# A change to a kernel

A Trainium2 kernel in Tile for eight cores. Each change is traced through the code before it is run; then its result is given, and at the end why.

## The inputs

From the reference program:

~~~python
D_MODEL = 1024
BATCH = 1
SEQ = 4096
DEPTH = 1
N_META = 16
N_Q_HEADS = 8
N_KV_HEADS = 2
HEAD_DIM = 64
Q_GROUP = N_Q_HEADS // N_KV_HEADS
ATTN_DIM = N_Q_HEADS * HEAD_DIM
KV_DIM = N_KV_HEADS * HEAD_DIM
WINDOW = 128
BLK = 128
PAD = BLK - N_META
N_BUCKETS = 32
MAX_DISTANCE = 128
CONV_CH = D_MODEL // 2
CONV_W = 3
IN_PROJ = ATTN_DIM + 2 * KV_DIM + 3 * CONV_CH
MIX_DIM = ATTN_DIM + CONV_CH
SPLITS = (ATTN_DIM, ATTN_DIM + KV_DIM, ATTN_DIM + 2 * KV_DIM,
          ATTN_DIM + 2 * KV_DIM + CONV_CH, ATTN_DIM + 2 * KV_DIM + 2 * CONV_CH)
N_GROUPS = 4
EXPERTS_PER_GROUP = 8
N_EXPERTS = N_GROUPS * EXPERTS_PER_GROUP
TOP_K = 2
D_EXPERT = D_MODEL // 2
MOE_BLK = 128
EPS = 1e-6
NEG_INF = -1e30
kernel_name = 'hymba_swa_sink_shortconv_hier_moe'
_drawn_inputs = setup_float32
def setup_float32(seed: int = 0) -> dict:
    key = jax.random.key(0)
    ks = jax.random.split(key, 20)
    f32 = jnp.float32
    def nrm(k, shape, scale):
        return jax.random.normal(k, shape, f32) * scale
    def gain(k, shape):
        return 1.0 + 0.02 * jax.random.normal(k, shape, f32)
    return {
        'x': nrm(ks[0], (BATCH, SEQ, D_MODEL), 1.0),
        'meta_tokens': nrm(ks[1], (N_META, D_MODEL), 1.0),
        'rel_bias': nrm(ks[2], (N_BUCKETS, N_Q_HEADS), 0.2),
        'mix_norm_g': gain(ks[3], (DEPTH, D_MODEL)),
        'w_in': nrm(ks[4], (DEPTH, D_MODEL, IN_PROJ), D_MODEL ** -0.5),
        'q_norm_g': gain(ks[5], (DEPTH, HEAD_DIM)),
        'k_norm_g': gain(ks[6], (DEPTH, HEAD_DIM)),
        'attn_sinks': nrm(ks[7], (DEPTH, N_Q_HEADS), 0.5),
        'conv_w': nrm(ks[8], (DEPTH, CONV_W, CONV_CH), CONV_W ** -0.5),
        'attn_out_norm_g': gain(ks[9], (DEPTH, ATTN_DIM)),
        'conv_out_norm_g': gain(ks[10], (DEPTH, CONV_CH)),
        'w_out': nrm(ks[11], (DEPTH, MIX_DIM, D_MODEL), MIX_DIM ** -0.5),
        'ffn_norm_g': gain(ks[12], (DEPTH, D_MODEL)),
        'w_group_router': nrm(ks[13], (DEPTH, D_MODEL, N_GROUPS), D_MODEL ** -0.5),
        'b_group_router': nrm(ks[14], (DEPTH, N_GROUPS), 0.01),
        'w_expert_router': nrm(ks[15], (DEPTH, D_MODEL, N_GROUPS, EXPERTS_PER_GROUP), D_MODEL ** -0.5),
        'b_expert_router': nrm(ks[16], (DEPTH, N_GROUPS, EXPERTS_PER_GROUP), 0.01),
        'w_gate': nrm(ks[17], (DEPTH, N_EXPERTS, D_MODEL, D_EXPERT), D_MODEL ** -0.5),
        'w_up': nrm(ks[18], (DEPTH, N_EXPERTS, D_MODEL, D_EXPERT), D_MODEL ** -0.5),
        'w_down': nrm(ks[19], (DEPTH, N_EXPERTS, D_EXPERT, D_MODEL), D_EXPERT ** -0.5),
    }
def setup_float32(seed=0):
    import zlib
    import numpy as np
    out = dict(_drawn_inputs(seed))
    spreads = {}
    factors = {'q_norm_g': 2.948,
     'k_norm_g': 2.941,
     'attn_sinks': 64.0,
     'attn_out_norm_g': 11.251,
     'conv_out_norm_g': 10.965,
     'b_group_router': 25.205,
     'b_expert_router': 21.337,
     'ffn_norm_g': 6.099}
    for name, (base, spread) in spreads.items():
        noise = np.random.default_rng([zlib.crc32(name.encode()), seed]).standard_normal(out[name].shape)
        drawn = base * np.exp(spread * noise) if base else spread * noise
        out[name] = __import__('jax').numpy.asarray(drawn.astype(out[name].dtype))
    for name, factor in factors.items():
        out[name] = (out[name] * factor).astype(out[name].dtype)
    return out
def setup_inputs():
    return {k: jnp.asarray(v).astype(jnp.bfloat16) for k, v in setup_float32(0).items()}
~~~

## The kernel

This version passes the check below. Parts that the changes do not touch are left out, as marked.

~~~python
import math
import ml_dtypes
import numpy as np
import concourse.bass as bass
from concourse import mybir
from concourse.libnrt import PhysicalAddress, get_dma_mask_from_physical, logical_to_physical_core_id
from concourse.kernels.custom_comms.mesh import tile_mesh_allgather_device, tile_mesh_alltoall_device
RG = [list(range(8))]
BF = mybir.dt.bfloat16
F32 = mybir.dt.float32
F16 = mybir.dt.float16
FR = mybir.dt.float32r
I32 = mybir.dt.int32
U32 = mybir.dt.uint32
AF = mybir.ActivationFunctionType
OP = mybir.AluOpType
AX = mybir.AxisListType
CAP = 128
NX = 256
KB = 1024
EPS = 1e-6
def input_shard_spec():
    return {}
def _bucket_table():
    n = np.arange(256)
    nf = np.maximum(n, 1).astype(np.float32)
    large = 16 + (np.log(nf / np.float32(16)) / math.log(128 / 16) * 16).astype(np.int32)
    b = np.where(n < 16, n, np.minimum(large, 31))
    oh = np.zeros((32, 384), np.float32)
    neg = np.full((8, 384), -1e30, np.float32)
    for j in range(128, 256):
        oh[b[255 - j], j] = 1.0
        neg[:, j] = 0.0
    return oh, neg
def _place(specs, limit):
    best = None
    keys = [
# ... lines 38 to 65 left out
class Mem:
    def __init__(self, pool, limit, table):
        self.pool, self.table = pool, table
        size = {}
        for n, (shape, dtype, t0, t1, bufs) in table.items():
            per = -(-int(np.prod(shape[1:])) * mybir.dt.size(dtype) // 128) * 128
            size[n] = (per * bufs, t0, t1)
        self.offs = _place(size, limit)
        self.size = size
    def __call__(self, name):
        shape, dtype, t0, t1, bufs = self.table[name]
        off, per = self.offs[name], self.size[name][0] // bufs
        if bufs == 1:
            return self.pool.tile(list(shape), dtype, name=name, offset=off)
        return [self.pool.tile(list(shape), dtype, name=f"{name}_{i}", offset=off + i * per) for i in range(bufs)]
def kernel(tc, ins, outs):
# ... lines 82 to 93 left out
    cf_np = np.concatenate([eye, bd, np.tile(rowc, (128, 1)), np.arange(256, dtype=np.float32)[None].repeat(128, 0)], 1)
# ... lines 95 to 109 left out
    toep_d = nc.dram_tensor("toep", [8, 384], BF)
    NS = 8 * CAP
    send_d = [nc.dram_tensor("send_d", [NS, 1024], BF)] * 2
    recv_d = [nc.dram_tensor(f"recv_d{p}", [NS, 1024], BF) for p in range(2)]
    yrecv_d = [nc.dram_tensor(f"yrecv_d{p}", [NS, 1024], BF) for p in range(2)]
    gath_d = [[nc.dram_tensor(f"gath_d{p}{t}", [7, 128, 1024], BF) for t in range(2)] for p in range(2)]
    with tc.sbuf_pool(name="cst", bufs=1) as cst, tc.sbuf_pool(name="small", bufs=2) as sm, \
            tc.sbuf_pool(name="big", bufs=1) as bigp, tc.psum_pool(name="ps", bufs=1) as ps:
        table = {
# ... lines 119 to 152 left out
            "asq": ([128, 4, 256], BF, 1.5, 4.3, 1),
            "p_": ([128, 4, 256], F16, 1.5, 4.3, 2),
            "pts": ([128, 2, 2, 2, 128], F16, 1.5, 4.3, 2),
            "ht0": ([128, 2, 1024], F32, 3, 10, 1),
            "ht1": ([128, 2, 1024], F32, 5, 10, 1),
            "hx0": ([128, 2, 1024], BF, 3, 3.5, 1),
            "hx1": ([128, 2, 1024], BF, 5, 5.5, 1),
            "hg": ([128, 1024], F32, 3, 3.5, 1),
            "hTr": ([128, 8, 128], FR, 3, 5, 2),
            "XT": ([128, 8, NX], BF, 5.6, 8, 4),
            "xg": ([128, 1024], BF, 4.1, 8, 8),
            "act": ([128, 4, NX], BF, 5.6, 8, 2),
            "sg": ([128, 2, NX], F32, 5.6, 8, 2),
            "yt": ([128, 1024], BF, 5.6, 8, 4),
            "yg": ([128, 1024], BF, 6.6, 10, 4),
            "mine0": ([128, 2, 1024], BF, 6.6, 10, 1),
            "mine1": ([128, 2, 1024], BF, 8.5, 10, 1),
        }
        for el, (tg, tu, td) in enumerate(((1.6, 1.6, 1.6), (1.6, 1.6, 4.1), (4.1, 4.1, 4.6), (4.6, 4.6, 5.6))):
            table[f"wg{el}"] = ([128, 8, 512], BF, tg, 8, 1)
            table[f"wu{el}"] = ([128, 8, 512], BF, tu, 8, 1)
            table[f"wd{el}"] = ([128, 4, 1024], BF, td, 8, 1)
        M = Mem(bigp, 188 * KB, table)
        def big(shape=(128, 1024), dtype=F32, name="big"):
            return ps.tile(list(shape), dtype, name=name, tag="big", bufs=2)
        def mid(shape=(128, 512), dtype=F32, name="mid"):
            return ps.tile(list(shape), dtype, name=name, tag="mid", bufs=2)
        def cvp(shape=(128, 512), dtype=F32, name="cv"):
            return ps.tile(list(shape), dtype, name=name, tag="cv", bufs=2)
        sml = mid
        def after(d_, deps):
            for g_ in deps:
                tc.add_manual_dep(d_.ins, g_.ins.name, mybir.DependencyInfo(mybir.DependencyClass.Sync, mybir.DependencyReason.DATA), reason="order of the DMAs")
# ... lines 186 to 188 left out
        rb = cst.tile([32, 8], BF, name="rb")
        nc.scalar.dma_start(out=rb[:], in_=ins["rel_bias"][:, :])
        ohs = M("ohs")
        nc.scalar.dma_start(out=ohs[:], in_=oh_d[:])
        negs = M("negs")
        nc.scalar.dma_start(out=negs[:], in_=neg_d[:])
        pnz = (pid + 7) // 8
        xs = x[0, bass.ds(pid * 512, 512)].rearrange("(t p) d -> p t d", p=128)
        for t in range(4):
            nc.sync.dma_start(out=xts[t + 1], in_=xs[:, t])
        cf = cst.tile([128, 354], F32, name="cf")
        nc.sync.dma_start(out=cf[:], in_=cf_d[:])
        idf = cf[:, 0:128]
        io32, iog, drow = cf[:, 256:288], cf[:, 288:320], cf[:, 320:352]
        jcol = cf[:, 352:354]
        gb = M("gb")
        nc.sync.dma_start(out=gb[:], in_=ins["mix_norm_g"][0].partition_broadcast(128))
        x32 = x[0].rearrange("(b p) d -> b p d", p=128)
        halo = nc.sync.dma_start(out=xh[:], in_=x32[bass.ds((pid * 4 - pnz).with_bounds(min_val=0, max_val=31), 1)].rearrange("o p d -> p (o d)"))
        nc.sync.dma_start(out=xh[112:128], in_=ins["meta_tokens"][:, :], cond=(pid < 1))
        w_in = ins["w_in"][0].rearrange("(k p) n -> p k n", p=128)
        wqr = M("wqr")
        wkb = M("wkb")
        wkr = M("wkr")
        for k in range(0, 8, 2):
            d_ = nc.gpsimd.dma_start(out=wqr[:, k:k + 2], in_=w_in[:, k:k + 2, 0:512])
            after(d_, [halo])
        nc.sync.dma_start(out=wkb[:], in_=w_in[:, :, 512:640])
        cb = cst.tile([128, 512], BF, name="cb")
        nc.sync.dma_start(out=cb[:], in_=cb_d[:])
        idb, exch, tri_b, ones_b = cb[:, 0:128], cb[:, 128:256], cb[:, 256:384], cb[:, 384:512]
        prow = cst.tile([32, 128], BF, name="prow")
# ... lines 221 to 233 left out
        sinkb = cst.tile([128, 8], BF, name="sinkb")
# ... lines 235 to 237 left out
        pmask = cst.tile([128, 8], F32, name="pmask")
        nc.sync.dma_start(out=pmask[:], in_=pm_d[:][bass.ds(pid, 1)].rearrange("o e -> (o e)").partition_broadcast(128))
        brt = cst.tile([128, 36], BF, name="brt")
        nc.sync.dma_start(out=brt[:, 0:4], in_=ins["b_group_router"][0].partition_broadcast(128))
        nc.sync.dma_start(out=brt[:, 4:36], in_=ins["b_expert_router"][0].rearrange("g e -> (g e)").partition_broadcast(128))
        gfb = cst.tile([128, 1024], BF, name="gfb")
# ... lines 244 to 249 left out
        eps = cst.tile([128, 1], F32, name="eps")
        nc.vector.memset(eps[:], EPS)
        idh = cst.tile([128, 128], F16, name="idh")
        nc.vector.tensor_copy(idh[:], idf)
        bdr = cst.tile([128, 128], FR, name="bdr")
# ... lines 255 to 265 left out
        prm = cst.tile([128, 32], F32, name="prm")
        wrr = cst.tile([128, 8, 36], FR, name="wrr")
# ... lines 268 to 273 left out
        ss = cst.tile([128, 5], F32, name="ss")
        for n_, i in enumerate([1, 2, 3, 4, 0]):
            junk = sm.tile([128, 1024], BF, name="junk", bufs=1)
            nc.scalar.activation(junk[:], xts[i], AF.Square, accum_out=ss[:, i:i + 1])
            rst = sm.tile([128, 1], F32, name="rst")
# ... lines 279 to 302 left out
        nsink = cst.tile([128, 8], F32, name="nsink")
        nc.vector.tensor_scalar(nsink[:].rearrange("p (k a j) -> p k a j", k=2, a=2), sinkb[:].rearrange("p (k j a) -> p k a j", k=2, j=2), -1.0, None, op0=OP.mult)
        cnt_ = [0]
        def qk_norm(psm, n, g, dsts):
            i = cnt_[0] % 2
            cnt_[0] += 1
            sq, rs = sqs[i], rss[i]
            nc.scalar.activation(sq[:, 0:n], psm[:, 0:n], AF.Square)
            pm = big()
            nc.tensor.matmul(pm[:, 0:n], bdr[:], sq[:, 0:n], start=True, stop=True)
            nc.scalar.activation(rs[:, 0:n], pm[:, 0:n], AF.Ln, bias=eps[:])
            nc.scalar.activation(rs[:, 0:n], rs[:, 0:n], AF.Exp, scale=-0.5)
            for (cs, d) in dsts:
                nc.vector.scalar_tensor_tensor(d, psm[:, cs], g, rs[:, cs], op0=OP.mult, op1=OP.mult)
# ... lines 317 to 340 left out
        after(zd, [biasd])
        def conv(part):
            cT = cTp[part]
            t0 = 126 + 256 * part
# ... lines 345 to 368 left out
        htp = [M(f"ht{p}") for p in range(2)]
# ... lines 370 to 372 left out
        W = []
# ... lines 374 to 379 left out
        stores = []
        def load_w(el, which=(0, 1, 2), deps=()):
            ei = pid * 4 + el
            for i in which:
                src = ins[("w_gate", "w_up", "w_down")[i]]
                d_ = nc.sync.dma_start(out=W[el][i][:], in_=src[0, bass.ds(ei, 1)].rearrange("o (k p) f -> p (o k) f", p=128))
                after(d_, [*deps, wdma[max(0, len(wdma) - 2)]])
                wdma.append(d_)
# ... lines 388 to 394 left out
        def attention(part):
            aT = aTp[part]
            for bl in range(2):
                b = part * 2 + bl
                bs = slice(bl * 128, (bl + 1) * 128)
                for kv in range(2):
                    S = big([128, 2, 512])
                    for a in range(2):
                        nc.tensor.matmul(S[:, a], exch, bias[:, kv * 4 + a:kv * 4 + 4:2], start=True, stop=False)
                        if b == 0:
                            nc.tensor.matmul(S[:, a], ones_b[0:1, :], mr[:], start=False, stop=False)
                    for j in range(2):
                        for a in range(2):
                            nc.tensor.matmul(S[:, a, j * 256:(j + 1) * 256], qTp[part][a * 64:(a + 1) * 64, kv * 2 + j, bs], kT[a * 64:(a + 1) * 64, kv, b * 128:b * 128 + 256], start=False, stop=j == 1)
                    Sv = S[:].rearrange("p j (h s) -> p (j h) s", h=2)
                    hs = slice(kv * 4, kv * 4 + 4)
                    nm = sm.tile([128, 4], F32, name="nm")
                    nc.vector.tensor_reduce(nm[:], Sv, axis=AX.X, op=OP.max)
                    nc.vector.scalar_tensor_tensor(nm[:], nm[:], -1.0, nsink[:, hs], op0=OP.mult, op1=OP.min)
                    es = sm.tile([128, 4], F32, name="es")
                    nc.vector.tensor_tensor(es[:], nm[:], nsink[:, hs], op=OP.subtract)
                    p_, pts = pbs[kv], ptss[kv]
                    den = sm.tile([128, 4], F32, name="den")
                    for h in range(4):
                        nc.scalar.activation(p_[:, h], Sv[:, h], AF.Exp, bias=nm[:, h:h + 1], accum_out=den[:, h:h + 1])
                    nc.scalar.activation(es[:], es[:], AF.Exp)
                    nc.vector.tensor_tensor(den[:], den[:], es[:], op=OP.add)
                    nc.vector.reciprocal(den[:], den[:])
                    for h in range(4):
                        nc.vector.tensor_scalar(p_[:, h], p_[:, h], den[:, h:h + 1], None, op0=OP.mult)
                    ptp = mid([128, 2, 2, 2, 128], F16)
                    for h in range(4):
                        for sh in range(2):
                            nc.tensor.transpose(ptp[:, sh, h // 2, h % 2], p_[:, h, sh * 128:(sh + 1) * 128], idh[:])
                    nc.scalar.copy(pts[:], ptp[:])
                    po = mid([128, 2, 128])
                    n = 0
                    for sh in range(2):
                        for par in range(2):
                            nc.tensor.matmul(po[:], vz[:, b + sh, kv, 64 - 64 * par:192 - 64 * par], pts[:, sh, par], start=n == 0, stop=n == 3)
                            n += 1
                    nc.vector.tensor_tensor(aT[:, kv * 2:kv * 2 + 2, bs], po[:], prm[:, 8 + kv * 2:10 + kv * 2].unsqueeze(2).to_broadcast([128, 2, 128]), op=OP.mult)
                    nc.scalar.activation(asq[:, kv * 2:kv * 2 + 2, bs], po[:], AF.Square)
        R = cst
        gates, rowis, gris, nis = [], [], [], []
        r2s = [[], []]
        def outproj(part):
            aT, cT, ht, hx = aTp[part], cTp[part], htp[part], hxp[part]
            lg = R.tile([128, 2, 40], F32, name=f"lg{part}")
            nc.vector.memset(lg[:, :, 4:8], -3e38)
            rn = R.tile([128, 2, 2], F32, name=f"rn{part}")
            for which, sq_ in ((0, csq), (1, asq)):
                pss = mid([128, 2, 2])
                for t in range(2):
                    for c in range(4):
                        nc.tensor.matmul(pss[:, t], sq_[:, c, t * 128:(t + 1) * 128], ones_b[:, 0:2], start=c == 0, stop=c == 3)
                nc.scalar.activation(rn[:, which], pss[:, :, 0], AF.Ln, bias=eps[:], scale=1 / 512.)
                nc.scalar.activation(rn[:, which], rn[:, which], AF.Exp, scale=-0.5)
            for t in range(2):
                bs = slice(t * 128, (t + 1) * 128)
                for hf in range(2):
                    hs_ = slice(hf * 512, (hf + 1) * 512)
                    ppc = mid()
                    for c in range(4):
                        nc.tensor.matmul(ppc[:], cT[:, c, bs], wor[:, 4 + c, hs_], start=c == 0, stop=c == 3)
                    nc.vector.scalar_tensor_tensor(ht[:, t, hs_], ppc[:], rn[:, 0, t:t + 1], xtp[part][:, t, hs_], op0=OP.mult, op1=OP.add)
                    ppa = mid()
                    for c in range(4):
                        nc.tensor.matmul(ppa[:], aT[:, c, bs], wor[:, c, hs_], start=c == 0, stop=c == 3)
                    nc.vector.scalar_tensor_tensor(ht[:, t, hs_], ppa[:], rn[:, 1, t:t + 1], ht[:, t, hs_], op0=OP.mult, op1=OP.add)
            yield
            for t in range(2):
                junk = sm.tile([128, 1024], BF, name="junk", bufs=1)
                r2 = R.tile([128, 1], F32, name=f"r2{part}{t}")
                r2s[part].append(r2)
                nc.scalar.activation(junk[:], ht[:, t], AF.Square, accum_out=r2[:])
                nc.scalar.activation(r2[:], r2[:], AF.Ln, bias=eps[:], scale=1 / 1024.)
                nc.scalar.activation(r2[:], r2[:], AF.Exp, scale=-0.5)
                if part == 0:
                    make_hx(part, t)
                hTr = hTrs[t]
                for hf in range(2):
                    tp = mid([128, 4, 128])
                    for k in range(4):
                        nc.tensor.transpose(tp[:, k], ht[:, t, hf * 512 + k * 128:hf * 512 + (k + 1) * 128], idf)
                    if hf == 0:
                        nc.vector.tensor_copy(hTr[:, 0:4], tp[:])
                    else:
                        nc.scalar.copy(hTr[:, 4:8], tp[:])
                yield
            for t in range(2):
                pl = mid([128, 36])
                for k in range(8):
                    nc.tensor.matmul(pl[:], hTrs[t][:, k], wrr[:, k], start=k == 0, stop=k == 7)
                nc.vector.scalar_tensor_tensor(lg[:, t, 0:4], pl[:, 0:4], r2s[part][t][:], brt[:, 0:4], op0=OP.mult, op1=OP.add)
                nc.vector.scalar_tensor_tensor(lg[:, t, 8:40], pl[:, 4:36], r2s[part][t][:], brt[:, 4:36], op0=OP.mult, op1=OP.add)
            yield
            yield from route(part, lg, hx)
        def make_hx(part, t):
            if part == 0:
                nc.gpsimd.tensor_tensor(hg[:], htp[part][:, t], gfb[:], op=OP.mult)
                nc.scalar.activation(hxp[part][:, t], hg[:], AF.Copy, scale=r2s[part][t][:])
                return
            nc.vector.scalar_tensor_tensor(hxp[part][:, t], htp[part][:, t], r2s[part][t][:], gfb[:], op0=OP.mult, op1=OP.mult)
        def route(part, lg, hx):
            g8 = R.tile([128, 2, 8], F32, name=f"g8{part}")
            gi8 = R.tile([128, 2, 8], U32, name=f"gi8{part}")
            e8 = R.tile([128, 2, 8], F32, name=f"e8{part}")
            ei8 = R.tile([128, 2, 8], U32, name=f"ei8{part}")
            gif = R.tile([128, 2], F32, name=f"gif{part}")
            eif = R.tile([128, 2, 2], F32, name=f"eif{part}")
            for t in range(2):
                nc.vector.max(g8[:, t], lg[:, t, 0:8])
            for t in range(2):
                nc.vector.max_index(gi8[:, t], g8[:, t], lg[:, t, 0:8])
            nc.vector.tensor_copy(gif[:], gi8[:, :, 0])
            msk = R.tile([128, 2, 32], F32, name=f"msk{part}")
            nc.vector.tensor_tensor(msk[:], iog.unsqueeze(1).to_broadcast([128, 2, 32]), gif[:].unsqueeze(2).to_broadcast([128, 2, 32]), op=OP.not_equal)
            em = R.tile([128, 2, 32], F32, name=f"em{part}")
            nc.vector.scalar_tensor_tensor(em[:], msk[:], -1e30, lg[:, :, 8:40], op0=OP.mult, op1=OP.add)
            for t in range(2):
                nc.vector.max(e8[:, t], em[:, t])
            for t in range(2):
                nc.vector.max_index(ei8[:, t], e8[:, t], em[:, t])
            nc.vector.tensor_copy(eif[:], ei8[:, :, 0:2])
            oh1 = R.tile([128, 2, 2, 32], F32, name=f"oh1{part}")
            io_b = io32.unsqueeze(1).to_broadcast([128, 2, 32])
            for j in range(2):
                nc.vector.tensor_tensor(oh1[:, j], io_b, eif[:, :, j:j + 1].to_broadcast([128, 2, 32]), op=OP.is_equal)
            ohb = R.tile([128, 2, 32], BF, name=f"ohb{part}")
            nc.vector.tensor_tensor(ohb[:], oh1[:, 0], oh1[:, 1], op=OP.add)
            ge = R.tile([128, 2, 4], F32, name=f"ge{part}")
            gs = R.tile([128, 2], F32, name=f"gs{part}")
            nc.vector.tensor_tensor(ge[:], lg[:, :, 0:4], g8[:, :, 0:1].to_broadcast([128, 2, 4]), op=OP.subtract)
            nc.scalar.activation(ge[:], ge[:], AF.Exp)
            nc.vector.tensor_reduce(gs[:], ge[:], axis=AX.X, op=OP.add)
            d21 = R.tile([128, 2], F32, name=f"d21{part}")
            nc.vector.tensor_tensor(d21[:], e8[:, :, 1], e8[:, :, 0], op=OP.subtract)
            nc.scalar.activation(d21[:], d21[:], AF.Exp)
            gate = R.tile([128, 2, 2], F32, name=f"gate{part}")
            t1 = R.tile([128, 2], F32, name=f"t1{part}")
            nc.vector.scalar_tensor_tensor(t1[:], d21[:], 1.0, gs[:], op0=OP.add, op1=OP.mult)
            nc.vector.reciprocal(gate[:, 0], t1[:])
            nc.vector.tensor_tensor(gate[:, 1], gate[:, 0], d21[:], op=OP.mult)
            gates.append(gate)
            if part == 1:
                for t in range(2):
                    make_hx(part, t)
            yield
            rk = mid([128, 3, 32])
            nc.tensor.matmul(rk[:, 0], tri_b, ohb[:, 0], start=True, stop=True)
            nc.tensor.matmul(rk[:, 1], tri_b, ohb[:, 1], start=True, stop=False)
            nc.tensor.matmul(rk[:, 1], ones_b, ohb[:, 0], start=False, stop=True)
            nc.tensor.matmul(rk[:, 2], ones_b, ohb[:, 0], start=True, stop=False)
            nc.tensor.matmul(rk[:, 2], ones_b, ohb[:, 1], start=False, stop=True)
            cnt = R.tile([128, 32], F32, name=f"cnt{part}")
            nc.vector.tensor_copy(cnt[:], rk[:, 2])
            cntall = R.tile([128, 8, 32], F32, name=f"cntall{part}")
            tile_mesh_allgather_device(tc, cntall[:], cnt[:], "R p f -> S p R f", replica_groups=RG)
            yield
            bse = R.tile([128, 8, 4], F32, name=f"bse{part}")
            c4 = cnt[:].rearrange("p (d e) -> p d e", e=4)
            nc.gpsimd.memset(bse[:], 0.0)
            nc.vector.tensor_copy(bse[:, :, 1:2], c4[:, :, 0:1])
            nc.vector.tensor_tensor(bse[:, :, 2:3], c4[:, :, 0:1], c4[:, :, 1:2], op=OP.add)
            nc.vector.tensor_tensor(bse[:, :, 3:4], bse[:, :, 2:3], c4[:, :, 2:3], op=OP.add)
            pos = R.tile([128, 2, 32], F32, name=f"pos{part}")
            nc.vector.tensor_tensor(pos[:], rk[:, 0:2], bse[:].rearrange("p d e -> p (d e)").unsqueeze(1).to_broadcast([128, 2, 32]), op=OP.add)
            pen = R.tile([128, 2, 32], F32, name=f"pen{part}")
            nc.vector.tensor_scalar(pen[:], pos[:], float(CAP), 4096.0, op0=OP.is_ge, op1=OP.mult)
            nc.vector.tensor_tensor(pos[:], pos[:], drow.unsqueeze(1).to_broadcast([128, 2, 32]), op=OP.add)
            nc.vector.tensor_tensor(pos[:], pos[:], pen[:], op=OP.add)
            rows = R.tile([128, 2, 2], F32, name=f"rows{part}")
            tmp = sm.tile([128, 2, 2, 32], F32, name="tmp")
            nc.vector.tensor_tensor(tmp[:], oh1[:], pos[:].unsqueeze(1).to_broadcast([128, 2, 2, 32]), op=OP.mult)
            nc.vector.tensor_reduce(rows[:], tmp[:], axis=AX.X, op=OP.add)
            rowi = R.tile([128, 2, 2], I32, name=f"rowi{part}")
            nc.vector.tensor_copy(rowi[:], rows[:])
            rowc_ = R.tile([128, 2, 2], I32, name=f"rowc{part}")
            nc.vector.tensor_scalar(rowc_[:], rows[:], float(NS - 1), None, op0=OP.min)
            rowis.append(rowc_)
            sc = []
            for t in range(2):
                for j in range(2):
                    i_ = nc.gpsimd.indirect_dma_start(
                        out=send_d[part][:], out_offset=bass.IndirectOffsetOnAxis(ap=rowi[:, j, t:t + 1], axis=0),
                        in_=hx[:, t], in_offset=None, bounds_check=NS - 1, oob_is_err=False)
                    for o_ in sc:
                        tc.declare_no_dep(i_.ins, o_.ins, reason="disjoint rows")
                    sc.append(i_)
            tile_mesh_alltoall_device(tc, recv_d[part][:].flatten(), send_d[part][:].flatten(), "R (S c) -> S (R c)", replica_groups=RG)
            yield
            ca = cntall[:].rearrange("p o (d e) -> p o d e", e=4)[:, :, bass.ds(pid, 1)].rearrange("p o d e -> p o (d e)")
            cr = R.tile([128, 8, 4], F32, name=f"cr{part}")
            nc.vector.tensor_copy(cr[:], ca)
            rb_ = R.tile([128, 9, 4], F32, name=f"rbs{part}")
            nc.gpsimd.memset(rb_[:], 0.0)
            nc.vector.tensor_copy(rb_[:, 0:8, 1:2], cr[:, :, 0:1])
            nc.vector.tensor_tensor(rb_[:, 0:8, 2:3], cr[:, :, 0:1], cr[:, :, 1:2], op=OP.add)
            nc.vector.tensor_tensor(rb_[:, 0:8, 3:4], rb_[:, 0:8, 2:3], cr[:, :, 2:3], op=OP.add)
            ce = R.tile([128, 8, 4], F32, name=f"ce{part}")
            nc.vector.tensor_scalar(ce[:], rb_[:, 0:8], -1.0, float(CAP), op0=OP.mult, op1=OP.add)
            nc.vector.tensor_scalar(ce[:], ce[:], 0.0, None, op0=OP.max)
            nc.vector.tensor_tensor(ce[:], ce[:], cr[:], op=OP.min)
            dl = R.tile([128, 8, 4], F32, name=f"dl{part}")
            nc.gpsimd.memset(rb_[:, 8:9], 8192.0)
            nc.vector.tensor_tensor(dl[:], rb_[:, 1:9], rb_[:, 0:8], op=OP.subtract)
            nc.vector.scalar_tensor_tensor(dl[:], dl[:], float(CAP), ce[:], op0=OP.add, op1=OP.subtract)
            ca_, cb_ = ce, R.tile([128, 8, 4], F32, name=f"cumb{part}")
            cc_ = R.tile([128, 8, 4], F32, name=f"cumc{part}")
            for (src, dst, s_) in ((ce, cb_, 1), (cb_, cc_, 2), (cc_, cb_, 4)):
                nc.vector.tensor_copy(dst[:, 0:s_], src[:, 0:s_])
                nc.vector.tensor_tensor(dst[:, s_:8], src[:, s_:8], src[:, 0:8 - s_], op=OP.add)
            cum = cb_
            le = R.tile([128, 4, 2, 8], F32, name=f"le{part}")
            nc.vector.tensor_tensor(le[:], cum[:].rearrange("p o e -> p e o").unsqueeze(2).to_broadcast([128, 4, 2, 8]),
                                    jcol.unsqueeze(1).unsqueeze(3).to_broadcast([128, 4, 2, 8]), op=OP.is_le)
            nc.vector.tensor_tensor(le[:], le[:], dl[:].rearrange("p o e -> p e o").unsqueeze(2).to_broadcast([128, 4, 2, 8]), op=OP.mult)
            gr = R.tile([128, 4, 2], F32, name=f"gr{part}")
            nc.vector.tensor_reduce(gr[:], le[:], axis=AX.X, op=OP.add)
            nc.vector.tensor_tensor(gr[:], gr[:], jcol.unsqueeze(1).to_broadcast([128, 4, 2]), op=OP.add)
            nc.vector.tensor_tensor(gr[:], gr[:], rb_[:, 0, :].unsqueeze(2).to_broadcast([128, 4, 2]), op=OP.add)
            gri = R.tile([128, 4, 2], I32, name=f"gri{part}")
            nc.vector.tensor_copy(gri[:], gr[:])
            ni = R.tile([128, 4], I32, name=f"ni{part}")
            nc.vector.tensor_scalar(ni[:], cum[:, 7], 4.0, float(NX), op0=OP.max, op1=OP.min)
            nb = R.tile([128, 4], I32, name=f"nb{part}")
            nc.vector.tensor_scalar(nb[:], cum[:, 7], 129.0, 510.0, op0=OP.is_ge, op1=OP.mult)
            nc.vector.tensor_scalar(nb[:], nb[:], 2.0, None, op0=OP.add)
            nis.append((ni, nb))
            gci = R.tile([128, 4, 2], I32, name=f"gci{part}")
            nc.vector.tensor_scalar(gci[:], gr[:], float(NS - 1), None, op0=OP.min)
            gris.append((gri, gci))
        ysc = {0: [], 1: []}
        xga = {0: [], 1: []}
        xcnt = [0]
        def fetch_dma(part, el):
            for i in range(2):
                xg = xgs[el * 2 + i]
                g_ = nc.gpsimd.indirect_dma_start(
                    out=xg[:], out_offset=None, in_=recv_d[part][:],
                    in_offset=bass.IndirectOffsetOnAxis(ap=gris[part][1][:, el, i:i + 1], axis=0))
                for o_ in ysc[part]:
                    tc.declare_no_dep(g_.ins, o_.ins, reason="disjoint rows")
                xga[part].append((el, g_))
        def fetch_pe(el):
            for i in range(2):
                xp = mid([128, 8, 128], BF)
                for k in range(8):
                    nc.tensor.transpose(xp[:, k], xgs[el * 2 + i][:, k * 128:(k + 1) * 128], idb)
                nc.vector.tensor_copy(XTs[el][:, :, i * 128:(i + 1) * 128], xp[:])
        def expert(part, el):
            wg, wu, wd = W[el]
            XT, act = XTs[el], acts[el % 2]
            E_ = mybir.EngineType
            eng3 = (E_.PE, E_.Activation, E_.DVE)
            n_ = nc.values_load(nis[part][0][0:1, el:el + 1], engines=eng3[:2], min_val=4, max_val=NX)
            n2_ = nc.values_load(nis[part][1][0:1, el:el + 1], engines=eng3, min_val=2, max_val=512)
            sl = (part * 4 + el) * 2
            pr, pr2 = nc.tensor.shape_register(sl), nc.tensor.shape_register(sl + 1)
            nc.tensor.move_shape([pr, pr2], [[(1, n_)], [(1, n2_)]])
            ar, ar2 = nc.scalar.shape_register(sl), nc.scalar.shape_register(sl + 1)
            nc.scalar.move_shape([ar, ar2], [[(1, n_), (NX, 2)], [(1, n2_)]])
            vr2 = nc.vector.shape_register(sl + 1)
            nc.vector.move_shape([vr2], [[(1, n2_)]])
            for m2 in range(2):
                gu = gus[m2]
                for mm in range(2):
                    m = m2 * 2 + mm
                    for (w_, s_) in ((wg, 0), (wu, 1)):
                        for k in range(8):
                            nc.tensor.matmul(gu[:, s_, mm].shape_from_register(pr), w_[:, k, m * 128:(m + 1) * 128], XT[:, k].shape_from_register(pr), start=k == 0, stop=k == 7)
                sg = sgs[m2]
                nc.scalar.activation(sg[:].shape_from_register(ar), gu[:, 0].shape_from_register(ar), AF.Silu)
                nc.vector.tensor_tensor(act[:, m2 * 2:m2 * 2 + 2], gu[:, 1], sg[:], op=OP.mult)
                if m2 == 0:
                    yield
            yield pr2, ar2, vr2
        def down(part, el, regs):
            pr2, ar2, vr2 = regs
            wg, wu, wd = W[el]
            act = acts[el % 2]
            for i in range(2):
                yt = yts[(el * 2 + i) % 4]
                for hf in range(2):
                    py = cvp()
                    hs_ = slice(hf * 512, (hf + 1) * 512)
                    dy = (lambda ap, r: ap.shape_from_register(r)) if i else (lambda ap, r: ap)
                    for k in range(4):
                        nc.tensor.matmul(dy(py[:], pr2), act[:, k, i * 128:(i + 1) * 128], dy(wd[:, k, hs_], pr2), start=k == 0, stop=k == 3)
                    nc.scalar.activation(dy(yt[:, hs_], ar2), dy(py[:], ar2), AF.Copy)
                i_ = nc.gpsimd.indirect_dma_start(
                    out=recv_d[part][:], out_offset=bass.IndirectOffsetOnAxis(ap=gris[part][0][:, el, i:i + 1], axis=0),
                    in_=yt[:], in_offset=None, bounds_check=NS - 1, oob_is_err=False)
                for o_ in ysc[part]:
                    tc.declare_no_dep(i_.ins, o_.ins, reason="disjoint rows")
                for (e_, o_) in xga[part]:
                    if e_ != el:
                        tc.declare_no_dep(i_.ins, o_.ins, reason="disjoint rows")
                ysc[part].append(i_)
        def give_back(part):
            tile_mesh_alltoall_device(tc, yrecv_d[part][:].flatten(), recv_d[part][:].flatten(), "R (S c) -> S (R c)", replica_groups=RG)
        def comb_gather(part):
            for t in range(2):
                for j in range(2):
                    nc.gpsimd.indirect_dma_start(
                        out=ygs[t * 2 + j][:], out_offset=None, in_=yrecv_d[part][:],
                        in_offset=bass.IndirectOffsetOnAxis(ap=rowis[part][:, j, t:t + 1], axis=0))
        def comb_add(part):
            mine, ht, gate = minep[part], htp[part], gates[part]
            for t in range(2):
                nc.vector.scalar_tensor_tensor(ht[:, t], ygs[t * 2][:], gate[:, 0, t:t + 1], ht[:, t], op0=OP.mult, op1=OP.add)
                yield
                nc.vector.scalar_tensor_tensor(mine[:, t], ygs[t * 2 + 1][:], gate[:, 1, t:t + 1], ht[:, t], op0=OP.mult, op1=OP.add)
                yield
        def collect(part):
            mine, gds = minep[part], gath_d[part]
            with tc.collective(replica_groups=RG, shared_outs=[g_[:] for g_ in gds], sems=3) as cc:
                passed = cc.remote_sem_update_broadcast(cc.sems[2]).ins
                for arm in tc.SwitchCoreId([mybir.EngineType.Pool], n=512):
                    rank = arm.logical % 8
                    phys = [logical_to_physical_core_id(arm.logical - rank + r, arm.node_id_4, trn_type="TRN2") for r in range(8)]
                    masks = {r: get_dma_mask_from_physical(phys[r], phys[0]) for r in range(1, 8)}
                    for t in range(2):
                        if rank == 0:
                            cc.wait_inc(cc.sems[t], sum(bin(m).count("1") for m in masks.values()), acquire=[gds[t][:]])
                        else:
                            pa = PhysicalAddress.from_phys(phys[0])
                            cc.remote_dma(gds[t][rank - 1], mine[:, t], remote_sem=cc.sems[t], pid=pa.pnc, routing_id=pa.rid,
                                          dma_engine_mask=masks[rank])
                cc.wait_inc(cc.sems[2], passed.remote_sem_inc(), acquire=[g_[:] for g_ in gds])
            po_ = out[0].rearrange("(r q t p) d -> r q t p d", q=2, t=2, p=128)
            for t in range(2):
                for r in range(8):
                    d_ = nc.sync.dma_start(out=po_[r, part, t], in_=gds[t][r - 1] if r else mine[:, t], cond=(pid < 1))
                    if part == 0:
                        after(d_, stores[-3:-2])
                        stores.append(d_)
        def memset_late():
            for t_ in (yts[1], yts[3], *sgs, *gus):
                n_ = int(np.prod(t_.shape[1:]))
                dst = t_[:].rearrange({2: "p a -> p a", 3: "p a b -> p (a b)", 4: "p a b c -> p (a b c)"}[len(t_.shape)])
                nc.scalar.activation(dst.rearrange("p (a b) -> p a b", b=128), ones_b.unsqueeze(1).to_broadcast([128, n_ // 128, 128]), AF.Copy, scale=0.0)
        load_w(0)
        load_w(1, (0, 1))
# ... lines 740 to 742 left out
        for _ in range(4):
            next(o0)
        with tc.high_priority():
            for _ in o0:
                pass
        attention(1)
        conv(1)
        E_ = mybir.EngineType
        with tc.manual_schedule(engines={E_.PE, E_.Activation, E_.DVE, E_.Pool}):
            o1 = outproj(1)
            next(o1)
            gus = [big([128, 2, 2, NX], name=f"gu{i}") for i in range(2)]
            for el in range(4):
                fetch_dma(0, el)
# ... lines 757 to 761 left out
            fetch_pe(1)
            g0 = [g_ for (_, g_) in xga[0]]
            load_w(1, (2,), g0)
            load_w(2, (0, 1, 2), g0)
            load_w(3, (0, 1, 2), g0)
            next(o1)
            x_ = expert(0, 0)
            next(x_)
            next(o1)
            next(o1)
            r00 = next(x_)
            fetch_pe(2)
            down(0, 0, r00)
            r01 = [*expert(0, 1)][1]
            for _ in o1:
                pass
            fetch_pe(3)
            down(0, 1, r01)
            for el in range(4):
                fetch_dma(1, el)
            r02 = [*expert(0, 2)][1]
            down(0, 2, r02)
            r03 = [*expert(0, 3)][1]
            fetch_pe(0)
            down(0, 3, r03)
            give_back(0)
            fetch_pe(1)
            r10 = [*expert(1, 0)][1]
            fetch_pe(2)
            comb_gather(0)
            r11 = [*expert(1, 1)][1]
            ca = comb_add(0)
            next(ca)
            next(ca)
# ... lines 796 to 811 left out
~~~

## The check

Each version is built for the chip and then run in the instruction-level simulator with its race detector on. The run must end, and the outputs must be finite and agree with the reference within bounds. A version can fail by a data race, a semaphore race, a deadlock, NaN or inf, wrong values, a read of memory that it has not written, or a refusal by the build. The simulator fills memory that was never written with NaN and refuses most reads of bytes that still belong to an earlier tile. Tile gives a tile its slot at its first write; tiles of one tag take their slots in the order in which the code first writes them, while other ready work may be reordered; a deadlock over slots is found when the kernel is built. The race detector takes semaphore waits and drains, with what follows from them, as order. Queue order serves between TensorE's matmuls and transposes, except in the row-tile case below; on another engine it does not order a compute instruction's write after an earlier compute instruction's read, whatever the distance. It also counts as data races, when nothing orders them, two engines on one PSUM bank and 32-partition quadrant, reads included; two matmuls from different row tiles of one tiling mode into one bank and quadrant; and two Pool instructions in which different Q7 cores both read or both write the same 16 partitions, the cores being counted from each operand's start partition. A wait on an engine's compute instruction covers its earlier compute instructions. Most reads of SBUF or PSUM bytes last written under another tensor's name are refused, padding included.

## Change 1, to the kernel above

~~~diff
--- before.py
+++ after.py
@@ -165,6 +165,19 @@
             "sg": ([128, 2, NX], F32, 5.6, 8, 2),
             "yt": ([128, 1024], BF, 5.6, 8, 4),
             "yg": ([128, 1024], BF, 6.6, 10, 4),
+            "vhx": ([128, 1024], BF, 6.1, 6.1, 1),
+            "vce": ([128, 8, 32], F32, 6.1, 6.1, 1),
+            "vpb": ([128, 8, 32], F32, 6.1, 6.1, 1),
+            "vhT": ([128, 8, 256], BF, 6.1, 6.2, 1),
+            "vgo": ([128, 2, 2, 32], F32, 6.1, 6.2, 1),
+            "vst": ([128, 32], F32, 6.1, 6.2, 1),
+            "vrk": ([128, 2, 32], F32, 6.1, 6.2, 1),
+            "vgt": ([128, 2, 32], F32, 6.1, 6.2, 1),
+            "vwg": ([128, 8, 128], BF, 6.2, 6.2, 1),
+            "vwu": ([128, 8, 128], BF, 6.2, 6.2, 1),
+            "vwd": ([128, 1024], BF, 6.2, 6.2, 1),
+            "va": ([128, 256], BF, 6.2, 6.2, 1),
+            "vsg": ([128, 256], F32, 6.2, 6.2, 1),
             "mine0": ([128, 2, 1024], BF, 6.6, 10, 1),
             "mine1": ([128, 2, 1024], BF, 8.5, 10, 1),
         }
@@ -437,6 +450,8 @@
                     nc.scalar.activation(asq[:, kv * 2:kv * 2 + 2, bs], po[:], AF.Square)
         R = cst
         gates, rowis, gris, nis = [], [], [], []
+        ohbs, ohs1, cnts, bses = [], [], [], []
+        lim = cst.tile([128, 2, 96], F32, name="lim")
         r2s = [[], []]
         def outproj(part):
             aT, cT, ht, hx = aTp[part], cTp[part], htp[part], hxp[part]
@@ -537,6 +552,8 @@
             nc.vector.reciprocal(gate[:, 0], t1[:])
             nc.vector.tensor_tensor(gate[:, 1], gate[:, 0], d21[:], op=OP.mult)
             gates.append(gate)
+            ohbs.append(ohb)
+            ohs1.append(oh1)
             if part == 1:
                 for t in range(2):
                     make_hx(part, t)
@@ -558,6 +575,8 @@
             nc.vector.tensor_copy(bse[:, :, 1:2], c4[:, :, 0:1])
             nc.vector.tensor_tensor(bse[:, :, 2:3], c4[:, :, 0:1], c4[:, :, 1:2], op=OP.add)
             nc.vector.tensor_tensor(bse[:, :, 3:4], bse[:, :, 2:3], c4[:, :, 2:3], op=OP.add)
+            cnts.append(cntall)
+            bses.append(bse)
             pos = R.tile([128, 2, 32], F32, name=f"pos{part}")
             nc.vector.tensor_tensor(pos[:], rk[:, 0:2], bse[:].rearrange("p d e -> p (d e)").unsqueeze(1).to_broadcast([128, 2, 32]), op=OP.add)
             pen = R.tile([128, 2, 32], F32, name=f"pen{part}")
@@ -625,6 +644,9 @@
             gci = R.tile([128, 4, 2], I32, name=f"gci{part}")
             nc.vector.tensor_scalar(gci[:], gr[:], float(NS - 1), None, op0=OP.min)
             gris.append((gri, gci))
+            nc.vector.tensor_reduce(lim[:, part, 0:64], cntall[:].rearrange("p o (d e) -> p (o d) e", e=4), axis=AX.X, op=OP.add)
+            nc.vector.tensor_reduce(lim[:, part, 64:96], cntall[:].rearrange("p o f -> p f o"), axis=AX.X, op=OP.add)
+            nc.vector.tensor_scalar(lim[:, part, 64:96], lim[:, part, 64:96], float(CAP - NX), None, op0=OP.add)
         ysc = {0: [], 1: []}
         xga = {0: [], 1: []}
         xcnt = [0]
@@ -694,6 +716,70 @@
                 ysc[part].append(i_)
         def give_back(part):
             tile_mesh_alltoall_device(tc, yrecv_d[part][:].flatten(), recv_d[part][:].flatten(), "R (S c) -> S (R c)", replica_groups=RG)
+        def spill():
+            fm = cst.tile([128, 1], F32, name="fm")
+            nc.vector.tensor_reduce(fm[:], lim[:].rearrange("p a b -> p (a b)"), axis=AX.X, op=OP.max)
+            fi = cst.tile([128, 1], I32, name="fi")
+            nc.vector.tensor_scalar(fi[:], fm[:], float(CAP + 1), None, op0=OP.is_ge)
+            E_ = mybir.EngineType
+            any_ = nc.values_load(fi[0:1, 0:1], engines=(E_.PE, E_.Activation, E_.DVE, E_.Pool, E_.SP), min_val=0, max_val=1)
+            vhx, vhT, vgo, vgt, vst, vrk = (M(n) for n in ("vhx", "vhT", "vgo", "vgt", "vst", "vrk"))
+            vce, vpb = M("vce"), M("vpb")
+            vwg, vwu, vwd, va, vsg = (M(n) for n in ("vwg", "vwu", "vwd", "va", "vsg"))
+            with tc.If(any_ > 0):
+                for part in range(2):
+                    ht, gate, ohb, oh1, cntall = htp[part], gates[part], ohbs[part], ohs1[part], cnts[part]
+                    c4, p4, e4 = (t_[:].rearrange("p o (d e) -> p (o d) e", e=4) for t_ in (cntall, vpb, vce))
+                    nc.vector.memset(vpb[:], 0.0)
+                    for e in range(1, 4):
+                        nc.vector.tensor_tensor(p4[:, :, e:e + 1], p4[:, :, e - 1:e], c4[:, :, e - 1:e], op=OP.add)
+                    nc.vector.tensor_scalar(vce[:], vpb[:], -1.0, float(CAP), op0=OP.mult, op1=OP.add)
+                    nc.vector.tensor_scalar(vce[:], vce[:], 0.0, None, op0=OP.max)
+                    nc.vector.tensor_tensor(vce[:], vce[:], cntall[:], op=OP.min)
+                    nc.vector.tensor_tensor(vce[:], vce[:], pmask[:].unsqueeze(2).to_broadcast([128, 8, 32]), op=OP.mult)
+                    nc.vector.tensor_reduce(vst[:], vce[:].rearrange("p o f -> p f o"), axis=AX.X, op=OP.add)
+                    rk = mid([128, 2, 32])
+                    nc.tensor.matmul(rk[:, 0], tri_b, ohb[:, 0], start=True, stop=True)
+                    nc.tensor.matmul(rk[:, 1], tri_b, ohb[:, 1], start=True, stop=False)
+                    nc.tensor.matmul(rk[:, 1], ones_b, ohb[:, 0], start=False, stop=True)
+                    own = bses[part][:].rearrange("p d e -> p (d e)").unsqueeze(1).to_broadcast([128, 2, 32])
+                    nc.vector.tensor_tensor(vrk[:], rk[:], vst[:].unsqueeze(1).to_broadcast([128, 2, 32]), op=OP.add)
+                    nc.vector.tensor_scalar(vrk[:], vrk[:], float(NX), None, op0=OP.is_ge)
+                    nc.vector.tensor_tensor(vgt[:], rk[:], own, op=OP.add)
+                    nc.vector.tensor_scalar(vgt[:], vgt[:], float(CAP), None, op0=OP.is_ge)
+                    nc.vector.tensor_tensor(vrk[:], vrk[:], vgt[:], op=OP.max)
+                    nc.vector.tensor_tensor(vgo[:], oh1[:], vrk[:].unsqueeze(1).to_broadcast([128, 2, 2, 32]), op=OP.mult)
+                    nc.vector.tensor_tensor(vgo[:], vgo[:], gate[:].unsqueeze(3).to_broadcast([128, 2, 2, 32]), op=OP.mult)
+                    gl = sm.tile([128, 2, 2], F32, name="gl")
+                    nc.vector.tensor_reduce(gl[:], vgo[:], axis=AX.X, op=OP.add)
+                    nc.vector.tensor_tensor(gate[:], gate[:], gl[:], op=OP.subtract)
+                    nc.vector.tensor_tensor(vgt[:], vgo[:, 0], vgo[:, 1], op=OP.add)
+                    for t in range(2):
+                        nc.vector.scalar_tensor_tensor(vhx[:], ht[:, t], r2s[part][t][:], gfb[:], op0=OP.mult, op1=OP.mult)
+                        vp = mid([128, 8, 128], BF)
+                        for k in range(8):
+                            nc.tensor.transpose(vp[:, k], vhx[:, k * 128:(k + 1) * 128], idb)
+                        nc.vector.tensor_copy(vhT[:, :, t * 128:(t + 1) * 128], vp[:])
+                    with tc.For_i(0, 32, 1) as e:
+                        gcol = sm.tile([128, 2], F32, name="gcol")
+                        nc.vector.tensor_copy(gcol[:].unsqueeze(2), vgt[:, :, bass.ds(e, 1)])
+                        for c in range(4):
+                            fs = slice(c * 128, (c + 1) * 128)
+                            for (dst, nm) in ((vwg, "w_gate"), (vwu, "w_up")):
+                                nc.sync.dma_start(out=dst[:], in_=ins[nm][0, bass.ds(e, 1), :, fs].rearrange("o (k p) f -> p (o k) f", p=128))
+                            nc.sync.dma_start(out=vwd[:], in_=ins["w_down"][0, bass.ds(e, 1), fs].rearrange("o p d -> p (o d)"))
+                            g_, u_ = cvp(), cvp()
+                            for (o_, w_) in ((g_, vwg), (u_, vwu)):
+                                for k in range(8):
+                                    nc.tensor.matmul(o_[:, 0:256], w_[:, k], vhT[:, k], start=k == 0, stop=k == 7)
+                            nc.scalar.activation(vsg[:], g_[:, 0:256], AF.Silu)
+                            nc.vector.tensor_tensor(va[:], u_[:, 0:256], vsg[:], op=OP.mult)
+                            for t in range(2):
+                                for hf in range(2):
+                                    hs_ = slice(hf * 512, (hf + 1) * 512)
+                                    py = mid()
+                                    nc.tensor.matmul(py[:], va[:, t * 128:(t + 1) * 128], vwd[:, hs_], start=True, stop=True)
+                                    nc.vector.scalar_tensor_tensor(ht[:, t, hs_], py[:], gcol[:, t:t + 1], ht[:, t, hs_], op0=OP.mult, op1=OP.add)
         def comb_gather(part):
             for t in range(2):
                 for j in range(2):
@@ -777,6 +863,7 @@
                 pass
             fetch_pe(3)
             down(0, 1, r01)
+            spill()
             for el in range(4):
                 fetch_dma(1, el)
             r02 = [*expert(0, 2)][1]
~~~

### Trace

1. The hunks, in order.
 - The table gains thirteen tiles: vhx, vce and vpb at 6.1 to 6.1; vhT, vgo, vst, vrk and vgt at 6.1 to 6.2; vwg, vwu, vwd, va and vsg at 6.2 to 6.2.
 - Four lists and `lim` [128, 2, 96] F32 in cst are added.
 - `route` keeps ohb, oh1, cntall and bse, and at its end three Vector instructions write `lim`.
 - `spill()` is new. It holds a flag, a `values_load` on five engines, an `If`, and a `For_i` over 32 experts. It uses tags mid and cv, plus gl and gcol in sm.
 - `spill()` is called after `down(0, 1, r01)` and before `fetch_dma(1, el)`.

2. Space. At 6.2 the printed living tiles are ht0 and ht1 (16 KiB), XT 16, xg 16, act 4, sg 4, yt 8, and the weights 96. That is 160 KiB. The new ones at 6.2 are 4096+512+128+256+256+2048+2048+2048+512+1024 = 12928 bytes, so about 172.6 KiB against 188. At 6.6 the older code already adds yg 8 KiB and mine0 4 KiB to the same 160, which is 640 bytes less. cst grows by about 1 KiB and sm by a few hundred bytes. Rows 119 to 152 and `_place` are left out, so the full total cannot be formed. The printed part shows no excess.

3. Do the zero-length lives, 6.1 to 6.1 and 6.2 to 6.2, put several tiles on one address? That depends on whether `_place` counts touching ends as overlap, and its lines are left out. A hint is printed: hTr lives 3 to 5 and ht1 lives 5 to 10, yet `outproj(1)` writes ht1, then writes hTrs while ht1 is still read. Touching ends are thus meant to be simultaneous. No clash follows from the printed lines.

4. Is `lim` complete before it is read? Its index `part` is 0 in o0, which `for _ in o0: pass` exhausts, and 1 in o1, which `for _ in o1: pass` exhausts ahead of `fetch_pe(3)`. The first reduction takes [128, 64, 4] into columns 0:64, the second [128, 32, 8] into 64:96. Together they cover all 96 columns of both parts, so `fm` reads 192 written values. Output and input are F32, so no low-precision sum arises.

5. What does the flag mean? Column (o, d) is what source o sends to core d. Columns 64:96 hold an expert's total plus CAP - NX = -128. `is_ge` CAP + 1 = 129 therefore fires for a source-to-core count of 129 or more, or an expert total of 257 or more. `pen` drops at pos >= 128 and `ni` caps at 256, so the flag is exact. Averages: 256 tokens times 2 over 8 cores is 64 per pair, and 2048 tokens times 2 over 32 experts is 128. Router logits have a spread near 6 (ffn gain 6.099), while the group bias is about 0.25, so the loads stay fairly even. The version before drops any excess and still agrees with the reference. The flag is very probably 0.

6. Who loads the flag? `fi` is I32 in SBUF, written by Vector, and `values_load` takes it on PE, Activation, DVE, Pool and SP. These are all the engines used inside the `If`: Vector, TensorE, Scalar and SP's DMAs. Pool joins for the loop's all-engine barrier. The range 0..1 matches `is_ge`. Tile supplies the wait on the DVE write.

7. Can the flag be part of a cycle? It needs part 1's allgather of counts, whose Pool work comes in o1, ahead of `spill`. `fetch_dma(1, ...)` and `give_back(0)` follow on every core alike. SP's `load_w(1, (2,), g0)` and the `load_w` calls for experts 2 and 3 wait on g0, the part 0 gathers, all issued before. No wait points forward past the `If`.

8. Slots. gus hold both big slots, and spill asks for no big. In mid: rk is written, last read at `vgt[:], rk[:], own`, then two vp per part, then four py per c; each is freed by its one reader. In cv: g_ and u_ take both slots; for c=0, Silu frees g_ and the multiply frees u_; c=1 takes them again, and so on to c=3. The fetch_pe tiles before and after are freed by their copies. No circle.

9. Operands inside the branch. vp is [128, 8, 128] BF, 2048 bytes, one bank. rk repeats the older order: the start on rk[:, 1] clears bits, not the data of the finished rk[:, 0]; the PSUM page of the Trainium skill says `first_mm` clears bits only. g_ uses 256 F32 columns and py 512, at most one bank. Each Vector instruction has at most one PSUM tensor: rk with vst, u_ with vsg, py with ht. GpSimd touches no PSUM here.

10. Shapes. oh1 is [j, t, 32], vrk is [t, 32] with `unsqueeze(1)`, and gate is [j, t] with `unsqueeze(3)`. The result vgo summed over j gives [t, 32], from which column e goes into gcol [128, 2]. The `w_gate` slice becomes [128, 8, 128] and `w_down` [128, 1024]; both match. vwd rows are f and va rows are f, so py has tokens on partitions.

11. First writes inside the branch: vpb by memset, vce and vst by Vector, vhx before its transposes, vhT for t=0 then t=1 covering 256 columns, and vwg, vwu and vwd by DMA at the top of each c. Single buffers are rewritten at c+1, with Tile drawing the write-after-read. None of these is read outside the `If`, so a skipped branch leaves no reader of unwritten bytes.

12. State across the branch. gate and ht are changed in place only when taken. Later readers `comb_add(0)` and `comb_add(1)` come after and find the older values otherwise. vhx reads ht before the loop adds to it, so order holds in the taken case. pmask's contents lie in left-out lines, and they matter only if taken.

13. Shape registers: `r01` is consumed by `down(0, 1, r01)` ahead of the call, and `expert(0, 2)` loads anew behind it. None spans the branch. How `If` sits inside `manual_schedule` is the builder's affair and unseen; `If` and a nested `For_i` are both ordinary Tile forms.

14. Weighing. No certain fault stands. What remains possible is a build refusal over placement, or trouble with a conditional within a manual schedule. The riskiest new access is the five-engine read of `fi`, which rests on `lim`. The line `for _ in o1: pass` ahead of the call closes it. Forecast: the branch is skipped, the numbers stay as before, and the version should pass.

Verdict before the run: it passes the check (chance of passing: 70 in 100).

### Result

The version deadlocked.

~~~text
concourse.bass_interp.DeadlockException: Deadlock detected!
Tile vwg_2118 (needed by I-2170, BassTileLoopBlock from kernel.py::763) is waiting for a slot of tag 'offset=78976 bytes=2048 bufs=1 align_bytes=32' of pool 'big' (bufs=1); all of that tag's slots are held by vhx_2110.
If the tiles on a line above must be live at the same time, raise bufs= for their tag or give some of them another tag.
If tiles on the same bytes must be live at the same time, give one of them other bytes, for example with offset= or a larger ring window.
Core 0, ins I-2324, InstMemset from kernel.py::733 deadlocked waiting for instruction I-2170, BassTileLoopBlock from kernel.py::763 to start in instruction I-2324
Core 0, ins I-2325, InstTensorTensor from kernel.py::735 deadlocked waiting for instruction I-2324, InstMemset from kernel.py::733 to complete in instruction I-2325
Core 0, ins I-2326, InstTensorTensor from kernel.py::735 deadlocked waiting for instruction I-2325, InstTensorTensor from kernel.py::735 to complete in instruction I-2326
Core 0, ins I-2326, InstTensorTensor from kernel.py::735 deadlocked waiting for instruction I-2324, InstMemset from kernel.py::733 to complete in instruction I-2326
Core 0, ins I-2327, InstTensorTensor from kernel.py::735 deadlocked waiting for instruction I-2326, InstTensorTensor from kernel.py::735 to complete in instruction I-2327
Core 0, ins I-2328, InstTensorScalarPtr from kernel.py::736 deadlocked waiting for instruction I-2325, InstTensorTensor from kernel.py::735 to complete in instruction I-2328
Core 0, ins I-2328, InstTensorScalarPtr from kernel.py::736 deadlocked waiting for instruction I-2327, InstTensorTensor from kernel.py::735 to complete in instruction I-2328
Core 0, ins I-2328, InstTensorScalarPtr from kernel.py::736 deadlocked waiting for instruction I-2324, InstMemset from kernel.py::733 to complete in instruction I-2328
Core 0, ins I-2328, InstTensorScalarPtr from kernels/tile
~~~

## Trying a fix

The message says `vwg`, needed by the loop block at line 763, waits for 2048 bytes at offset 78976 held by `vhx`, while the memset at line 733 waits for that loop. Part 0 writes `vhx`, then its `For_i` writes `vwg`. `part` runs twice over the same tile objects, so `vhx` is used again in part 1, after part 0's loop. Its bytes cannot be released before that loop, and part 1 cannot start before it. The table lines `6.1, 6.1` set this off by letting `vwg` (6.2) share the bytes. `vce` and `vpb`, rewritten in part 1 from that memset, carry the same slip. A repair must keep all three apart from the loop's tiles. Extending their lives to 6.2 does so without new tile objects. The message is cut at its end.

~~~diff
--- before.py
+++ after.py
@@ -166,7 +166,7 @@
             "yt": ([128, 1024], BF, 5.6, 8, 4),
             "yg": ([128, 1024], BF, 6.6, 10, 4),
-            "vhx": ([128, 1024], BF, 6.1, 6.1, 1),
-            "vce": ([128, 8, 32], F32, 6.1, 6.1, 1),
-            "vpb": ([128, 8, 32], F32, 6.1, 6.1, 1),
+            "vhx": ([128, 1024], BF, 6.1, 6.2, 1),
+            "vce": ([128, 8, 32], F32, 6.1, 6.2, 1),
+            "vpb": ([128, 8, 32], F32, 6.1, 6.2, 1),
             "vhT": ([128, 8, 256], BF, 6.1, 6.2, 1),
             "vgo": ([128, 2, 2, 32], F32, 6.1, 6.2, 1),
~~~

All thirteen branch tiles are then live together at 6.2, so none should share bytes with another and the circle between `vhx` and `vwg` is gone. The printed total at 6.2 becomes 163840 + 12928 + 4096 = 180864 bytes against 192512. Left-out rows and the packing in `_place` remain a risk, as does a second fault in the conditional, its nested loop or its PSUM slots that the deadlock hid. Passing is more likely than not. Chance of passing: 70 in 100.

The patched version passed the check.

The pass confirms that the circle over slots is gone and that the placement still fits; it was not run on a chip. The patch cures the fault for the check, adds no wait and keeps the whole change. It gives up at most 4096 bytes of sharing at 6.2. "A repair must keep all three apart" is too strong: by the rule below, fresh `M(...)` tiles for each part would also do, if both the early tiles and the loop's tiles on their bytes are made anew. A fresh `vhx` alone would not do, since its part 1 write would wait for `vwg`, which part 1's loop uses again. The message shows shared bytes only for `vhx` and `vwg`. Whether `vce` and `vpb` shared bytes with a tile of the loop rests on the left-out `_place`, and they were not tested alone. The pass does not show whether the branch was taken, so it does not show that the arithmetic of the branch is right.

## Why change 1 failed

Tile releases a tile only after all of its accesses, and of overlapping tiles placed by offset it keeps the first writes in program order. A declared life only tells `_place` which bytes may be shared; it ends no tile. Slots are ordered at build time, so the circle closes whatever value `any_` would have.

Before the change, none of these tiles and no `For_i` between two uses of one of them existed, so this circle could not arise.

On a chip. The build stops while the instructions are being ordered, so no program exists and nothing reaches a chip.

The trace in hindsight. Step 3 asked the wrong question. It tested whether touching ends count as overlap and closed with "No clash follows from the printed lines". It did not ask whether the code keeps the declared lives. 6.1 and 6.2 do not touch, so `vhx`, `vce` and `vpb` may share bytes with the tiles that live only at 6.2. Running part 0, its `For_i`, then part 1 by hand would have shown that any such sharing closes a circle.

Step 2 left `vhx`, `vce` and `vpb` out of its 6.2 sum without asking whether they were dead there; as a sum of the declared lives, 12928 bytes is right. Step 8 looked for circles only in the PSUM tags mid, cv and big, and its "No circle" says nothing about the tiles of the SBUF pool `big`. Step 11 followed first writes through a single part. Step 14's "No certain fault stands" and the verdict are false for the same reason as step 3, and its "the branch is skipped" could not have helped, since slots are ordered at build time.

Step 14's first worry, a build refusal over placement, came near the fault: the build did stop over where the tiles lay, though over shared bytes and not over a lack of room. Its second worry is not borne out, since the patched version passed with the conditional within the manual schedule.

To carry over. When tiles are placed by declared lifetimes and created before a loop that uses an early-life tile again after a late-life tile, check that each tile's real first-to-last span across the trips fits its declared life. If it does not and the two share bytes, give the early-life tile bytes of its own, or create both tiles anew on each trip. A new early-life tile alone would still wait for a late-life tile that the next trip uses again.
